# A change to a kernel

A Trainium2 kernel in raw Bass. Each change is traced through the code before it is run; then its result is given, and at the end why.

## The inputs

From the reference program:

~~~python
D_MODEL = 1024
BATCH = 1
SEQ = 512
DEPTH = 2
DEC_BATCH = 1
DEC_SEQ = 64
PAST_LEN = 256
CHUNK = 64
N_MIXERS = 2
N_LAYERS_A = (DEPTH + 1) // 2
N_LAYERS_B = DEPTH // 2
HEAD_DIM = 64
N_HEADS_A = 16
N_KV_A = 4
GQA_REP = N_HEADS_A // N_KV_A
N_IDX_HEADS = 8
IDX_DIM = 64
IDX_ROPE_DIM = 32
TOPK_CAP = 256
N_HEADS_B = 16
D_FF = -(-8 * D_MODEL // (3 * 256)) * 256
ROPE_THETA = 10000.0
QBLOCK = 128
EPS = 1e-6
FORGET_BIAS_MEAN = 3.0
A_WIDTHS = (N_HEADS_A * HEAD_DIM, N_KV_A * HEAD_DIM, N_KV_A * HEAD_DIM, N_IDX_HEADS * IDX_DIM, IDX_DIM, N_IDX_HEADS)
A_IN = sum(A_WIDTHS)
B_INNER = N_HEADS_B * HEAD_DIM
B_WIDTHS = (B_INNER, B_INNER, B_INNER, B_INNER, N_HEADS_B)
B_IN = sum(B_WIDTHS)
kernel_name = "dsa_fox_streaming_encoder_step"
_drawn_inputs = setup_inputs
def setup_inputs(seed: int = 0) -> dict:
    key = jax.random.key(seed)
    ks = jax.random.split(key, 24)
    def nrm(k, shape, s):
        return jax.random.normal(k, shape, jnp.float32) * s
    d = D_MODEL
    return {
        "x_prompt": nrm(ks[0], (BATCH, SEQ, d), 1.0),
        "x_sample": nrm(ks[1], (DEC_BATCH, DEC_SEQ, d), 1.0),
        "cache_a_k": nrm(ks[2], (N_LAYERS_A, DEC_BATCH, PAST_LEN, N_KV_A, HEAD_DIM), 1.0),
        "cache_a_v": nrm(ks[3], (N_LAYERS_A, DEC_BATCH, PAST_LEN, N_KV_A, HEAD_DIM), 1.0),
        "cache_a_kidx": nrm(ks[4], (N_LAYERS_A, DEC_BATCH, PAST_LEN, IDX_DIM), 1.0),
        "cache_b_k": nrm(ks[5], (N_LAYERS_B, DEC_BATCH, PAST_LEN, N_HEADS_B, HEAD_DIM), 1.0),
        "cache_b_v": nrm(ks[6], (N_LAYERS_B, DEC_BATCH, PAST_LEN, N_HEADS_B, HEAD_DIM), 1.0),
        "cache_b_logf": jax.nn.log_sigmoid(FORGET_BIAS_MEAN + nrm(ks[7], (N_LAYERS_B, DEC_BATCH, PAST_LEN, N_HEADS_B), 1.0)),
        "c_prompt": nrm(ks[8], (BATCH, d), 1.0),
        "c_sample": nrm(ks[9], (DEC_BATCH, d), 1.0),
        "w_ada": nrm(ks[10], (DEPTH, d, 6 * d), 0.5 * d ** -0.5),
        "b_ada": nrm(ks[11], (DEPTH, 6 * d), 0.01),
        "g_mix": 1.0 + nrm(ks[12], (DEPTH, d), 0.02),
        "g_ffn": 1.0 + nrm(ks[13], (DEPTH, d), 0.02),
        "w_in_a": nrm(ks[14], (N_LAYERS_A, d, A_IN), d ** -0.5),
        "w_out_a": nrm(ks[15], (N_LAYERS_A, N_HEADS_A * HEAD_DIM, d), (N_HEADS_A * HEAD_DIM) ** -0.5),
        "w_in_b": nrm(ks[16], (N_LAYERS_B, d, B_IN), d ** -0.5),
        "b_forget": FORGET_BIAS_MEAN + nrm(ks[17], (N_LAYERS_B, N_HEADS_B), 0.1),
        "w_out_b": nrm(ks[18], (N_LAYERS_B, B_INNER, d), B_INNER ** -0.5),
        "w_ffn_in": nrm(ks[19], (DEPTH, d, 2 * D_FF), d ** -0.5),
        "w_ffn_out": nrm(ks[20], (DEPTH, D_FF, d), D_FF ** -0.5),
        "w_ada_final": nrm(ks[21], (d, 2 * d), 0.5 * d ** -0.5),
        "b_ada_final": nrm(ks[22], (2 * d,), 0.01),
        "g_final": 1.0 + nrm(ks[23], (d,), 0.02),
    }
def setup_inputs(seed=0):
    import zlib
    import numpy as np
    out = dict(_drawn_inputs(seed))
    spreads = {}
    factors = {'cache_b_k': 4.822,
     'cache_b_v': 3.725,
     'cache_b_logf': 8.0,
     'b_ada': 3.345,
     'g_mix': 2.806,
     'g_ffn': 7.159,
     'b_ada_final': 4.275,
     'g_final': 3.028}
    for name, (base, spread) in spreads.items():
        noise = np.random.default_rng([zlib.crc32(name.encode()), seed]).standard_normal(out[name].shape)
        drawn = base * np.exp(spread * noise) if base else spread * noise
        out[name] = __import__('jax').numpy.asarray(drawn.astype(out[name].dtype))
    for name, factor in factors.items():
        out[name] = (out[name] * factor).astype(out[name].dtype)
    return out
~~~

## The kernel

This version passes the check below. Parts that the changes do not touch are left out, as marked.

~~~python
from contextlib import ExitStack
import numpy as np
import concourse.bass as bass
from concourse import mybir
from concourse.alu_op_type import AluOpType as ALU
F32 = mybir.dt.float32
F32R = mybir.dt.float32r
BF16 = mybir.dt.bfloat16
ACT = mybir.ActivationFunctionType
ds = bass.ds
P = 128
D = 1024
NP_, NS = 512, 64
TOK = NP_ + NS
HALF = TOK // 2
NB = 2 * P
PAST = 256
NK = NP_ + PAST + NS
HD = 64
KT = D // P
# ... lines 21 to 23 left out
DFF = 2816
HT = DFF // P // 2
# ... lines 26 to 40 left out
U_OA = U_Q + PAIRS
U_F0 = U_OA + KT
FFN_N = 2 * HT + KT
U_FG = U_F0 + 2 * FFN_N
# ... lines 45 to 51 stand in the diff
N_ALL = N_A + N_B
W_S1, W_A11, W_S2, W_S3, W_A12, W_S4, W_A22 = range(7)
# ... lines 54 to 60 stand in the diff
            for _ in range(7):
                slots.append(at % 5)
                at += 1
        assert slots[-1] == 4
    return slots
SLOTS = ring_slots()
def last_use(q):
    first = 0 if q < 7 * N_A else 7 * N_A
    uses = [p for p in range(first, q) if SLOTS[p] == SLOTS[q]]
    return uses[-1] if uses else None
def pool_lo(n, i):
# ... lines 72 to 80 stand in the diff
T_K0, T_V0 = 18, 22
T_ADA2 = 26
T_A = 27
T_ADA3 = T_A + 4 * PAIRS
# ... lines 85 to 89 left out
def norm_count(nz, h=0):
    return 2 * nz + h if nz else 1
def y_base(nz, h=0):
# ... lines 93 to 105 left out
    for half in (32, 16):
# ... lines 107 to 119 left out
def encoder_step(nc, i, o):
    ctx = ExitStack()
    with ctx:
        def sem(name):
            return ctx.enter_context(nc.semaphore(name))
        def sb(name, shape, dt=F32, scope=ctx):
            return scope.enter_context(nc.sbuf_tensor(name, shape, dt))
        x = sb("x", [P, KT, TOK])
        act_hi = sb("act_hi", [P, KT, TOK], F32R)
        act_lo = sb("act_lo", [P, KT, TOK], F32R)
# ... lines 130 to 143 left out
        ada_row = sb("ada_row", [P, 512])
        mods = sb("mods", [P, 112, 2])
# ... lines 146 to 153 left out
        dsh = sb("dsh", [P, 4, 3])
# ... lines 155 to 160 left out
        fo = sb("fo", [P, KT, TOK], scope=s)
# ... lines 162 to 169 left out
        hid_hi = sb("hid_hi", [P, HT, TOK], F32R, scope=s)
        hid_lo = sb("hid_lo", [P, HT, TOK], F32R, scope=s)
        sg = sb("sg", [P, TOK], scope=s)
        hf = sb("hf", [P, TOK], scope=s)
        sb("acc_pad", [P, 2 * TOK + TOK + 11], scope=s)
# ... lines 175 to 183 stand in the diff
        b.close()
# ... lines 185 to 192 stand in the diff
        s.close()
        qo = sb("qo", [P, PAIRS, TOK])
        a = ExitStack()
        kT4 = sb("kT4", [P, NG, NK], scope=a)
# ... lines 197 to 260 left out
        lin = ctx.enter_context(nc.psum_tensor("lin", [P, 2, 2, 512], F32))
        S = ctx.enter_context(nc.psum_tensor("S", [P, 2, 512], F32))
        T = ctx.enter_context(nc.psum_tensor("T", [P, 512], F32))
        O = ctx.enter_context(nc.psum_tensor("O", [P, 512], F32))
# ... lines 265 to 273 left out
        mm_done, mm_half, res_done = sem("mm_done"), sem("mm_half"), sem("res_done")
        lin_free = [sem("lin_free0"), sem("lin_free1")]
# ... lines 276 to 299 left out
        hidhi_done, hid_ready, silu_done = sem("hidhi_done"), sem("hid_ready"), sem("silu_done")
# ... lines 301 to 308 left out
        s_sum, ws_hi, ws_lo_p, ws_lo_v = sem("s_sum"), sem("ws_hi"), sem("ws_lo_p"), sem("ws_lo_v")
        sp_done, x1_done, sv_step, sg_done, hf_done = (
            sem("sp_done"), sem("x1_done"), sem("sv_step"), sem("sg_done"), sem("hf_done"))
        t_raw, th_done, tl_p, tl_v = sem("t_raw"), sem("th_done"), sem("tl_p"), sem("tl_v")
        y_free = [sem("y_free0"), sem("y_free1")]
        block = ctx.enter_context(nc.Block())
        def lin_u(u, cut=HALF):
            return lin[:, u % 2, :, :].rearrange("p b c -> p (b c)")[:, 512 - cut:512 - cut + TOK]
        def half_tok(h):
            return slice(0, NB) if h == 0 else slice(NB, TOK)
        def raw_block(n, i):
# ... lines 320 to 328 stand in the diff
        def ada_slot(n):
            return ada_raw[:, n % 4, :] if n % 4 < 2 else ada_qo[:, n % 4 - 2, :]
        def probs(pr, k, e):
            return pr[:, PR[k] + e * (k + 1) * P:PR[k] + (e + 1) * (k + 1) * P]
        def free_count(u):
            return u // 2 + 1
# ... lines 335 to 343 left out
        def _(sp):
# ... lines 345 to 388 left out
            def rope_swap(u):
                sp.wait_ge(lin_free[u % 2], free_count(u))
# ... lines 391 to 455 left out
            def ffn_sum_loads(layer, half, u0, first, behind):
                wi, wo = i["w_ffn_in"][layer], i["w_ffn_out"][layer]
                for t in range(HT):
                    for g in range(2):
                        c0 = (half * HT + t) * P + g * DFF
# ... lines 461 to 513 left out
            def pair_load(n):
                if n < 2:
                    sp.wait_ge(ada_acc, 2 * 4 * KT)
                else:
                    sp.wait_ge(ws_lo_p, pool_lo(n - 2, W_A22))
# ... lines 519 to 544 left out
                dst = o["y_p"][0, t * P:(t + 1) * P, :] if t < 4 else o["y_s"][0]
                sp.dma_start(dst[:, h * 512:(h + 1) * 512], y_tok[0:P if t < 4 else NS, j, :]).then_inc(y_sent, 16)
            sp.wait_ge(out_sent, 16 * N_OUT_A)
            sp.wait_ge(kv_sent, 16 * 4 * PAIRS)
# ... lines 549 to 555 stand in the diff
                    steps = steps[a * kt // 4:b * kt // 4]
                if some is not None:
                    steps = some
                if steps[0] == (0, 0):
                    pe.wait_ge(whi_done, per * it + u + 1)
                    if u >= 2:
                        pe.wait_ge(lin_free[u % 2], (per // 2) * it + u // 2)
                for p, t in steps:
                    if (p, t) == (1, 0):
                        pe.wait_ge(wlo_done, per * it + u + 1)
                    if ready is not None and p != 1:
                        have, base = ready[p // 2]
                        pe.wait_ge(have, base + t + 1)
# ... lines 569 to 575 stand in the diff
            def half_part(u, h, kt, m, hi, lo, steps, base=None, count=False):
                tok = half_tok(h)
                if steps[0] == (0, 0) and h == 0:
                    pe.wait_ge(whi_done, u + 1)
                    pe.wait_ge(lin_free[u % 2], u // 2)
# ... lines 581 to 588 left out
                if steps[-1] == (2, kt - 1):
                    if h == 1:
                        last.then_inc(mm_done, 1)
# ... lines 592 to 604 left out
            def first_units(u, m, nz, base):
# ... lines 606 to 611 left out
                for kt in range(KT):
                    half_part(u, 1, KT, m, act_hi, act_lo, [(0, kt)], base)
                    half_part(u + 1, 1, KT, P, act_hi, act_lo, [(0, kt)])
                for p in (1, 2):
                    half_part(u, 1, KT, m, act_hi, act_lo, steps[p * KT:(p + 1) * KT], base)
                    half_part(u + 1, 1, KT, P, act_hi, act_lo, steps[p * KT:(p + 1) * KT])
            def after_norm(u, m, base):
                for kt in range(KT):
                    lin_part(u, None, KT, m, act_hi, act_lo, ready=split_ready(base), some=[(0, kt)])
                    lin_part(u + 1, None, KT, P, act_hi, act_lo, some=[(0, kt)])
                for p, v, cols in ((1, u, m), (1, u + 1, P), (2, u, m), (2, u + 1, P)):
# ... lines 623 to 630 stand in the diff
            def ada_step(n):
                b, kt = n // KT, n % KT
                if b == 0:
                    pe.wait_ge(ada0_in[kt], 16)
# ... lines 635 to 638 left out
                for j in range(4):
                    last = nc.tensor.matmul(O[32 * j:32 * j + 32, 0:512], cs_w[:, kt, :],
# ... lines 641 to 687 left out
            def norm_sums(nz, h=0):
# ... lines 689 to 695 left out
                for t in norm_tiles(nz, h):
                    tok = slice(t * P, (t + 1) * P) if t < 4 else slice(TOK - P, TOK)
# ... lines 698 to 724 left out
            def idx_unit(n):
# ... lines 726 to 732 left out
                rows, tok, keys, nk = ((P, qt * P, 0, (qt + 1) * P) if qt else (NS, NP_, NP_, PAST + NS))
# ... lines 734 to 772 left out
            pe.wait_ge(lin_free[U_V % 2], free_count(U_V))
# ... lines 774 to 776 left out
            pe.wait_ge(lin_free[(U_V + 1) % 2], free_count(U_V + 1))
# ... lines 778 to 904 left out
            pe.wait_ge(lin_free[(U_OA - 2) % 2], free_count(U_OA - 2))
# ... lines 906 to 909 left out
            pe.wait_ge(lin_free[(U_OA - 1) % 2], free_count(U_OA - 1))
            pe.wait_ge(cache_in, 16 * 7)
            for n in range(4 * PAIRS):
                if n + 2 < 4 * PAIRS:
                    s_wait(n + 2)
                    sa_unit(n + 2)
                ta_unit(n)
                if n >= 1:
# ... lines 918 to 933 stand in the diff
                    last_units(u0 + KT - 2, kt, hi, lo, nz)
            def ffn_half(u0, nz, act_base, hid_base, begin, middle, after, late=None, nz_out=None):
                if nz is not None:
                    first_units(u0, P, nz, act_base)
                else:
                    begin(0)
                    linear(u0)
                    begin(1)
                    linear(u0 + 1)
# ... lines 943 to 946 left out
                out_linear(u0 + 2 * HT, HT, ((hid_ready, hid_base),) * 2, hid_hi, hid_lo, after=after, nz=nz_out,
                           late=late)
# ... lines 949 to 962 left out
            def product(n, i):
                q = 7 * n + i
                first = n in (0, N_A)
                u_last = U_F1 + 2 * FULL - 1 if n == 0 else U_F1B - 1
                pe.wait_ge(ws_hi, q + 1)
                if i == W_S1:
# ... lines 969 to 975 stand in the diff
                    if n >= 1:
                        pe.wait_ge(sv_step, step(n - 1, S_C11))
                if i == W_S2 and n >= 1:
                    pe.wait_ge(sv_step, step(n - 1, S_C12))
                if i == W_S3 and n >= 1:
                    pe.wait_ge(sv_step, step(n - 1, S_C21))
                if i == W_A12:
                    pe.wait_ge(x1_done, n + 1)
                if i == W_S4:
                    pe.wait_ge(sv_step, step(n, S_U1))
                if i == W_A22:
                    pe.wait_ge(sv_step, step(n, S_U2))
                if n == 0 and i in (W_S1, W_S2, W_S3, W_A22):
                    pe.wait_ge(th_done, {W_S1: 1, W_S3: 2, W_S2: 3, W_A22: 4}[i])
                bank = {W_S1: B3, W_A11: B1, W_S2: B2, W_S3: B4, W_A12: B1, W_S4: B2, W_A22: B4}[i]
                for p in range(3):
# ... lines 992 to 996 left out
                    if p == 2 and n == 0:
                        if i in (W_S1, W_S2):
                            pe.wait_ge(tl_p, 1 if i == W_S1 else 2)
                        if i in (W_S3, W_A22):
                            pe.wait_ge(tl_v, 1 if i == W_S3 else 2)
# ... lines 1002 to 1019 left out
            def k_tokens(half, par, kp, t, it=0, tper=0, per=0):
                t_use(t + half, it, tper)
                if half == 0:
                    pe.wait_ge(lin_free[kp % 2], (per // 2) * it + free_count(kp))
# ... lines 1024 to 1031 left out
            def v_tokens(half, vp, t, it=0, tper=0, per=0):
                if half == 0:
                    pe.wait_ge(lin_free[vp % 2], (per // 2) * it + free_count(vp))
# ... lines 1035 to 1062 left out
            def b_body(it, last_turn):
                for r in range(2):
                    nxt = not (last_turn and r == 1)
                    for k in range(4):
# ... lines 1067 to 1074 left out
                        if not (last_turn and r == 1 and k == 3):
                            k2, r2 = (k + 1) % 4, r + (k == 3)
                            ready = []
                            if k2 == 0:
                                ready = b_ready(U_B + 4 * r2, r2 % 2, 1 + r2 // 2, it, 8)
# ... lines 1080 to 1087 left out
                        for half in range(2 if nxt else 0):
# ... lines 1089 to 1092 left out
                            lin_part(u, 1 + half, KT, P, act_hi, act_lo, it, 8)
# ... lines 1094 to 1096 left out
            out_linear(U_OB, KT, split_ready(ACT_OB), act_hi, act_lo, [(p, KT - 1) for p in range(3)],
                       after_out_b, nz=3)
            first_units(U_F1, P, 3, ACT_N3)
            for u in range(U_F1 + 2, U_F1 + 2 * FULL):
                linear(u)
# ... lines 1102 to 1108 stand in the diff
            out_linear(U_F1B, HT, ((hid_ready, 3 * HT),) * 2, hid_hi, hid_lo, nz=4, pairs=N_ALL)
            def out_tile(j):
                h, t = j % 2, j // 2
                w = P if t < 4 else NS
# ... lines 1113 to 1115 left out
                if j == 2:
                    pe.wait_ge(lin_free[0], U_END // 2)
                if j == 4:
                    pe.wait_ge(lin_free[1], U_END // 2)
# ... lines 1120 to 1131 left out
        def _(act):
            A = nc.scalar.activation
            def split_hi(u, n, it=0, per=0):
                act.wait_ge(raw_in[u % 2], 16 * ((per // 2) * it + u // 2 + 1))
                if u >= 2:
                    act.wait_ge(mm_done, per * it + u - 1)
                A(w_hi[:, u % 2, 0:n], w_raw[:, u % 2, 0:n], ACT.Copy).then_inc(whi_done, 1)
            act.wait_ge(cs_zero, 1)
            act.wait_ge(t_free, 1)
            A(cs_w[:, :, 0:2], vecs[:, 112:128].rearrange("p (s k) -> p k s", s=2), ACT.Silu).then_inc(cs_done, 1)
# ... lines 1142 to 1148 left out
            def norm0():
                A(root[:, 5:6], eps[:, 0:1], ACT.Sqrt)
                act.wait_ge(ss_done, 1)
                A(root[:, 0:5], S[:, 0, 0:5], ACT.Sqrt, scale=1.0 / D, bias=eps[:, 0:1]).then_inc(root_done, 1)
# ... lines 1153 to 1160 left out
            def square_half(nz, m, h):
                act.wait_ge(res_done, 4 * (nz - 1) + 2 * h + m - KT + 3)
                act.wait_ge(ssq_done, ssq_base(nz) + m)
                tok = half_tok(h)
                A(sq[:, m % 2, tok], x[:, m, tok], ACT.Square).then_inc(sq_done, 1)
            def root_half(nz, h):
                act.wait_ge(ss_done, norm_count(nz, h))
                cols = slice(0, 2) if h == 0 else slice(2, 5)
                A(root[:, cols], S[:, 0, cols], ACT.Sqrt, scale=1.0 / D, bias=eps[:, 0:1]).then_inc(root_done, 1)
# ... lines 1170 to 1187 left out
            def ada_evac(b):
# ... lines 1189 to 1191 left out
                A(ada_row[:, :], O[:, :], ACT.Copy).then_inc(ada_row_done, 1)
# ... lines 1193 to 1196 left out
            N = KT * P
            norm0()
            def raw_evac(u):
                r = rope_of(u)
                act.wait_ge(mm_done, u + 1)
# ... lines 1202 to 1207 left out
                last.then_inc(lin_free[u % 2], 1)
            def v_evac(u):
                act.wait_ge(mm_done, u + 1)
# ... lines 1211 to 1214 left out
                A(vTb[:, :], lin_u(u), ACT.Copy).then_inc(lin_free[u % 2], 1)
# ... lines 1216 to 1229 left out
            def idx_relu(n):
# ... lines 1231 to 1235 left out
                A(rel[0:rows, n % 2, :, 0:nk], S[0:rows, :, 0:nk], ACT.Relu).then_inc(rel_done, 1)
# ... lines 1237 to 1305 left out
            def out_copy(n):
# ... lines 1307 to 1310 left out
                if k == 3:
                    act.wait_ge(pv_done, n + 1)
                    A(qo[:, pair, 0:NP_], O[:, :], ACT.Copy).then_inc(o_copied, 1)
# ... lines 1314 to 1324 left out
            def o_hi(first, end):
                if first == 0:
                    act.wait_ge(mm_done, U_OB)
                act.wait_ge(o_free, PAIRS + end)
                for kt in range(first, end):
                    A(act_hi[:, kt, :], qo[:, kt, :], ACT.Copy).then_inc(acthi_done, 1)
            def out_stage(u0, n, n_next, nz=None, after=None, late=None):
                def tile(r, it, per, cols):
                    split_hi(u0 + r + 1, cols, it, per)
                    if nz is not None:
                        act.wait_ge(lin_free[(u0 + r) % 2], (per // 2) * it + free_count(u0 + r))
# ... lines 1336 to 1351 left out
            def in_tile(u0, hid_base, j, u, it, per, n2=N, split=True, cut=HALF, begin=None):
                if split:
                    split_hi(u + 1, N, it, per)
                if begin is not None:
                    ada_evac(begin)
                act.wait_ge(mm_done, per * it + u + 1)
                if u != U_F0:
                    act.wait_ge(hid_ready, (per // 2) * it + hid_base + j)
# ... lines 1360 to 1368 stand in the diff
                with act.Fori(0, HT - 2) as it:
                    in_tile(u0, hid_base, 1, u0 + 2, it, 2)
                in_tile(u0, hid_base, HT - 1, u0 + 2 * HT - 2, 0, 0, HT * P)
                ada_evac(middle)
                out_stage(u0 + 2 * HT, HT * P, n_next, nz, after, late)
            def hi_part(n, i):
# ... lines 1375 to 1378 left out
                else:
                    act.wait_ge(mm_done, (U_F1 + 2 * FULL if n == 0 else U_F1B) - (SLOTS[q] < 2))
                if i in (W_A11, W_A12, W_A22):
                    if i == W_A11:
# ... lines 1383 to 1402 stand in the diff
                    A(T_hi[:, j, :, :], T_raw[:, j, :, :], ACT.Copy).then_inc(th_done, 1)
                else:
                    act.wait_ge(mm_done, U_F1 + 2 * FULL)
                    A(act_hi[:, 0:4, HALF:TOK], T4_raw[:, :, :], ACT.Copy).then_inc(th_done, 1)
            def pair_stage(n0, n1, u_out):
                for n in range(n0, n1):
                    if n > n0:
                        silu_c12(n - 1)
                    hi_part(n, W_A12)
# ... lines 1412 to 1426 left out
                    else:
                        act.wait_ge(sp_done, 7 * n + W_A12 + 1)
# ... lines 1429 to 1437 left out
            act.wait_ge(mm_done, U_FG + 1)
            A(zb[:, :], lin_u(U_FG, NB)[0:16, :], ACT.Identity, bias=bias_f[:, 0:1])\
                .then_inc(lin_free[U_FG % 2], 1)
            act.wait_ge(lin_free[U_FG % 2], free_count(U_FG))
# ... lines 1442 to 1447 left out
            def q_evac(par, u, it=0, per=0, cut=HALF):
                act.wait_ge(mm_done, per * it + u + 1)
                A(qS_b[:, par, :], lin_u(u, cut), ACT.Copy).then_inc(lin_free[u % 2], 1)
            def v_evac_b(u, it=0, per=0):
                act.wait_ge(mm_done, per * it + u + 1)
                A(vTb_b[:, :], lin_u(u), ACT.Copy).then_inc(lin_free[u % 2], 1)
            def g_evac(par, u, it=0, per=0):
                act.wait_ge(mm_done, per * it + u + 1)
                A(gsig[:, par, :], lin_u(u), ACT.Exp, scale=-1.0).then_inc(lin_free[u % 2], 1)
# ... lines 1457 to 1485 left out
            act.wait_ge(mm_done, U_B + 2)
            A(kS_b[:, 0, 0:NP_], lin_u(U_B + 1)[:, 0:NP_], ACT.Copy)
            A(kS_b[:, 0, NP_ + PAST:NK], lin_u(U_B + 1)[:, NP_:TOK], ACT.Copy)\
                .then_inc(lin_free[(U_B + 1) % 2], 1)
# ... lines 1490 to 1532 left out
                b_body(it, False)
            b_body(PAIRS // 2 - 1, True)
            o_hi(KT - 1, KT)
# ... lines 1536 to 1554 stand in the diff
                hi_part(N_A, i)
            pair_stage(N_A, N_ALL, U_F1B)
            out_stage(U_F1B, HT * P, 0, 4)
            square_half(4, KT - 2, 0)
# ... lines 1559 to 1561 left out
            shift_half(4, 0, fo, f_done)
# ... lines 1563 to 1575 left out
        def _(pool):
# ... lines 1577 to 1603 left out
            def rope(u):
# ... lines 1605 to 1610 left out
                raw, par = rawb[:, r % 2, :], permb[:, r % 2, :]
                TT(par, par, tables[:, 1, :], ALU.mult).then_inc(rope_step, 1)
                TT(raw, raw, tables[:, 0, :], ALU.mult).then_inc(rope_step, 1)
# ... lines 1614 to 1622 left out
                TT(dst, raw, par, ALU.add).then_inc(rope_done, 1)
            N = KT * P
# ... lines 1625 to 1640 left out
            def split_pair(pair):
# ... lines 1642 to 1644 left out
                TT(act_lo[:, pair, :], qo[:, pair, :], act_hi[:, pair, :].bitcast(F32), ALU.subtract).then_inc(olo_done, 1)
# ... lines 1646 to 1685 left out
            for kt in range(KT - 1):
                pool.wait_ge(acthi_done, ACT_OB + kt + 1)
                TT(act_lo[:, kt, :], qo[:, kt, :], act_hi[:, kt, :].bitcast(F32), ALU.subtract).then_inc(act_ready, 1)
# ... lines 1689 to 1691 left out
            def lo_part(n, i):
                q = 7 * n + i
                pool.wait_ge(ws_hi, q + 1)
                raw = raw_block(n, i) if i in (W_A11, W_A12, W_A22) else sum_block(i)
                TT(ring(w_lo, q), raw, ring(w_hi, q).bitcast(F32), ALU.subtract).then_inc(ws_lo_p, 1)
            def t_lo(j):
                pool.wait_ge(th_done, 1 if j == 0 else 3)
                pool.wait_ge(t_raw, 3 if j == 0 else 4)
                TT(T_lo[:, j, :, :], T_raw[:, j, :, :], T_hi[:, j, :, :].bitcast(F32), ALU.subtract)\
                    .then_inc(tl_p, 1)
# ... lines 1702 to 1720 left out
        def _(dve):
# ... lines 1722 to 1803 left out
            def rope_idx(u):
# ... lines 1805 to 1809 left out
                raw, par = rawb[0:rows, r % 2, :], permb[0:rows, r % 2, :]
# ... lines 1811 to 1868 left out
            def max_unit(k, n, it, per, pr, ps, bias, bias_s, bank):
                dve.wait_ge(s_done, per * it + n + 1)
                tick(n % 8)
                nk, c0 = (k + 1) * P, 384 if k == 0 else 0
# ... lines 1873 to 1948 left out
            V.tensor_tensor(act_lo[:, PAIRS - 1, :], qo[:, PAIRS - 1, :], act_hi[:, PAIRS - 1, :].bitcast(F32),
                            ALU.subtract).then_inc(olo_done, 1)
            def residual_tile(u0, gate, r, it=0, per=0):
                u = u0 + r
                m = per * it + r
                dve.wait_ge(mm_done, per * it + u + 1)
# ... lines 1955 to 1959 left out
                last.then_inc(lin_free[u % 2], 1)
# ... lines 1961 to 1964 left out
            def residual_half(u0, gate, nz, m, h):
# ... lines 1966 to 1968 left out
                else:
                    dve.wait_ge(mm_done, u + 1)
# ... lines 1971 to 1974 left out
            def tick_free(u, c):
                V.memset(cell[:, c:c + 1], 0.0).then_inc(lin_free[u % 2], 1)
# ... lines 1977 to 1991 left out
            def ffn_tile(u0, hid_base, it, cut=HALF):
                dve.wait_ge(mm_done, 2 * it + u0 + 2)
                dve.wait_ge(lin_free[u0 % 2], it + free_count(u0))
                V.tensor_tensor(hf[:, :], sg[:, :], lin_u(u0 + 1, cut), ALU.mult).then_inc(lin_free[(u0 + 1) % 2], 1)
                dve.wait_ge(hidhi_done, it + hid_base + 1)
                V.tensor_tensor(hid_lo[:, ds(it, 1), :].rearrange("p a c -> p (a c)"), hf[:, :],
                                hid_hi[:, ds(it, 1), :].rearrange("p a c -> p (a c)").bitcast(F32), ALU.subtract)\
                    .then_inc(hid_ready, 1)
            def ada_sums(k):
# ... lines 2001 to 2004 left out
                for e in range(2):
                    dst, raw = acc[:, b % 2, e, :], ada_raw[:, k % 2, :]
                    if kt == 0:
                        V.tensor_scalar(dst, raw, cs_w[:, 0, e:e + 1], None, ALU.mult).then_inc(ada_acc, 1)
# ... lines 2009 to 2062 left out
            def k_evac(par, u, it=0, per=0):
                dve.wait_ge(mm_done, per * it + u + 1)
                V.tensor_copy(kS_b[:, par, 0:NP_], lin_u(u)[:, 0:NP_])
                V.tensor_copy(kS_b[:, par, NP_ + PAST:NK], lin_u(u)[:, NP_:TOK])\
                    .then_inc(lin_free[u % 2], 1)
            def gate(par, u, it=0, per=0):
                dve.wait_ge(lin_free[u % 2], (per // 2) * it + free_count(u))
# ... lines 2070 to 2079 left out
            def b_body(it, last_turn):
                for r in range(2):
                    nxt = not (last_turn and r == 1)
                    for k in range(4):
# ... lines 2084 to 2096 left out
                        if k == 0:
# ... lines 2098 to 2100 left out
                            V.tensor_tensor(qo[:, ds(pair, 1), NP_:TOK].rearrange("p a c -> p (a c)"), T[:, 0:NS],
                                            gsig[:, r, NP_:TOK], ALU.mult).then_inc(t_free, 1)
                        gate_piece(r, k + 1, it)
                        if k == 3:
                            dve.wait_ge(gsig_step, 12 * it + 6 * r + 6)
                            dve.wait_ge(pv_done, 8 * it + n + 1)
                            V.tensor_tensor(qo[:, ds(pair, 1), 0:NP_].rearrange("p a c -> p (a c)"), O[:, :],
                                            gsig[:, r, 0:NP_], ALU.mult).then_inc(o_free, 1)
# ... lines 2109 to 2123 left out
            V.tensor_tensor(act_lo[:, KT - 1, :], qo[:, KT - 1, :], act_hi[:, KT - 1, :].bitcast(F32), ALU.subtract)\
                .then_inc(act_ready, 1)
            for m in range(KT - 2):
                residual_tile(U_OB, 64, m)
                if m == 0:
                    ada_mods(6, T_ADA[6])
                    multiplier(4, T_ADA[6])
# ... lines 2131 to 2158 stand in the diff
                    dve.wait_ge(th_done, 2)
                    V.tensor_tensor(T_lo[:, 2, :, :], T_raw[:, 2, :, :], T_hi[:, 2, :, :].bitcast(F32),
                                    ALU.subtract).then_inc(tl_v, 1)
                else:
                    dve.wait_ge(th_done, 4)
                    V.tensor_tensor(act_lo[:, 0:4, HALF:TOK], T4_raw[:, :, :], act_hi[:, 0:4, HALF:TOK].bitcast(F32),
                                    ALU.subtract).then_inc(tl_v, 1)
            def s_add(n, i):
                a11, a12, a21, a22 = [ada_raw[:, n % 2, c * Q4:(c + 1) * Q4] for c in range(4)]
                if i == W_S1:
                    dve.wait_ge(pair_in[n % 2], 32 * (n // 2 + 1))
                    if n >= 1:
                        dve.wait_ge(ws_lo_v, vec_lo(n - 1, W_S1))
                    ins = V.tensor_tensor(sum_block(i), a21, a22, ALU.add)
                elif i == W_S2:
                    dve.wait_ge(s_sum, 4 * n + 1)
                    ins = V.tensor_tensor(sum_block(i), sum_block(W_S1), a11, ALU.subtract)
                elif i == W_S3:
                    ins = V.tensor_tensor(sum_block(i), a11, a21, ALU.subtract)
                else:
                    dve.wait_ge(s_sum, 4 * n + 2)
                    if n >= 1:
                        dve.wait_ge(ws_lo_v, vec_lo(n - 1, W_S4))
                    ins = V.tensor_tensor(sum_block(i), a12, sum_block(W_S2), ALU.subtract)
                ins.then_inc(s_sum, 1)
            def lo_part(n, i):
                q = 7 * n + i
                dve.wait_ge(ws_hi, q + 1)
                V.tensor_tensor(ring(w_lo, q), sum_block(i), ring(w_hi, q).bitcast(F32), ALU.subtract)\
# ... lines 2188 to 2200 stand in the diff
                    if n >= 1:
                        dve.wait_ge(sv_step, step(n - 1, S_C21))
                if which == S_U3:
                    dve.wait_ge(hid_ready, 2 * HT + FULL + n)
                if own:
                    dve.wait_ge(sv_step, step(n, own))
                V.tensor_tensor(out, in0, in1, ALU.add).then_inc(sv_step, 1)
# ... lines 2208 to 2218 stand in the diff
                    if n > n0:
                        combine(n - 1, S_C21)
                    if n + 1 < n1:
                        s_add(n + 1, W_S1)
                    if n > n0:
                        gate_pair(n - 1)
                    lo_part(n, W_S4)
                    if n > n0:
                        hid_lo_pair(n - 1)
                    combine(n, S_U1)
                    if n + 1 < n1:
                        s_add(n + 1, W_S2)
                    if n == 0:
# ... lines 2232 to 2238 stand in the diff
                    if n + 1 < n1:
                        s_add(n + 1, W_S3)
                        s_add(n + 1, W_S4)
                    combine(n, S_C12)
# ... lines 2243 to 2255 stand in the diff
                if m == KT - 2:
                    for i in (W_S1, W_S2, W_S3, W_S4):
                        s_add(N_A, i)
                    lo_part(N_A, W_S1)
            pair_stage(N_A, N_ALL)
# ... lines 2261 to 2312 left out
~~~

## The check

Each version is built for the chip and then run in the instruction-level simulator with its race detector on. The run must end, and the outputs must be finite and agree with the reference within bounds. A version can fail by a data race, a semaphore race, a deadlock, NaN or inf, wrong values, a read of memory that it has not written, or a refusal by the build. The simulator fills memory that was never written with NaN and refuses most reads of bytes that still belong to an earlier tile. The race detector takes semaphore waits and drains, with what follows from them, as order. Queue order serves between TensorE's matmuls and transposes, except in the row-tile case below; on another engine it does not order a compute instruction's write after an earlier compute instruction's read, whatever the distance. It also counts as data races, when nothing orders them, two engines on one PSUM bank and 32-partition quadrant, reads included; two matmuls from different row tiles of one tiling mode into one bank and quadrant; and two Pool instructions in which different Q7 cores both read or both write the same 16 partitions, the cores being counted from each operand's start partition. A wait on an engine's compute instruction covers its earlier compute instructions. Most reads of SBUF or PSUM bytes last written under another tensor's name are refused, padding included.

## Change 1, to the kernel above

~~~diff
--- before.py
+++ after.py
@@ -45,7 +45,7 @@
 U_B = U_FG + 1
 U_OB = U_B + 4 * PAIRS
 U_F1 = U_OB + KT
-FULL = 2
+FULL = 3
 U_F1B = U_F1 + 2 * FULL + KT
 U_END = U_F1B + KT
 N_A, N_B = HT - FULL, HT
@@ -54,7 +54,7 @@
 Q4 = 512
 def ring_slots():
     slots = []
-    for count, skips in ((N_A, (2, 4)), (N_B, (2, 4, 6))):
+    for count, skips in ((N_A, (2, 3, 5, 6)), (N_B, (2, 4, 6))):
         at = 0
         for n in range(count):
             at += n in skips
@@ -72,9 +72,11 @@
     return 5 * n + {W_A11: 1, W_S2: 2, W_S3: 3, W_A12: 4, W_A22: 5}[i]
 def vec_lo(n, i):
     return 2 * n + {W_S1: 1, W_S4: 2}[i]
-S_U1, S_U2, S_U3, S_C22, S_C11, S_C12, S_C21 = range(1, 8)
+S_U1, S_U2, S_U3, S_C11, S_C12, S_C21 = range(1, 7)
 def step(n, which):
-    return 7 * n + which
+    return 6 * n + which
+def hid_slot(half, tile):
+    return tile if half else (tile + HT - FULL) % HT
 T_ROWS, T_X, T_KC, T_KIC, T_ADA0 = 0, 2, 12, 14, 15
 T_KIW = 16
 T_ADA1 = 17
@@ -175,9 +177,10 @@
         acc = sb("acc", [P, 2, 2, 2048], scope=s)
         s.close()
         s = ExitStack()
-        sb("pair_pad", [P, 2 * HT * TOK + 2 * TOK], scope=s)
-        s_tmp = sb("s_tmp", [P, 3, Q4], scope=s)
-        sb("pair_pad2", [P, 3 * TOK + 11 - 3 * Q4], scope=s)
+        sb("pair_pad", [P, 2 * HT * TOK], scope=s)
+        Z = sb("Z", [P, 6, HALF], scope=s)
+        s_tmp = sb("s_tmp", [P, 2, Q4], scope=s)
+        sb("pair_pad2", [P, 2 * TOK + 11 - 2 * Q4], scope=s)
         T_hi = sb("T_hi", [P, 3, 4, HALF], F32R, scope=s)
         b = ExitStack()
         T_raw = sb("T_raw", [P, 3, 4, HALF], scope=b)
@@ -185,8 +188,6 @@
         T_lo = sb("T_lo", [P, 3, 4, HALF], F32R, scope=s)
         T4_raw = sb("T4_raw", [P, 4, HALF], scope=s)
         x1 = sb("x1", [P, HALF], scope=s)
-        u1 = sb("u1", [P, HALF], scope=s)
-        u2 = sb("u2", [P, HALF], scope=s)
         s.close()
         s = ExitStack()
         ada_qo = sb("ada_qo", [P, 2, 2048], scope=s)
@@ -320,9 +321,12 @@
             c = {W_A11: 0, W_A12: 1, W_A22: 3}[i] * Q4
             return ada_raw[:, n % 2, c:c + Q4]
         def sum_block(i):
-            return ada_row[:, :] if i == W_S4 else s_tmp[:, {W_S1: 0, W_S2: 1, W_S3: 2}[i], :]
+            return {W_S1: T[:, :], W_S4: O[:, :], W_S2: s_tmp[:, 0, :], W_S3: s_tmp[:, 1, :]}[i]
+        def pair_slot(n):
+            return hid_slot(0, n + FULL) if n < N_A else hid_slot(1, n - N_A)
         def ring(w, q):
             return w[:, :, :].rearrange("p a c -> p (a c)")[:, SLOTS[q] * Q4:(SLOTS[q] + 1) * Q4]
+        hP = S[:, :, :].rearrange("p b c -> p (b c)")[:, 0:TOK]
         B3, B2, B1, B4 = lin[:, 0, 0, 0:HALF], lin[:, 0, 1, 0:HALF], lin[:, 1, 0, 0:HALF], lin[:, 1, 1, 0:HALF]
         def ada0_slot(kt):
             return ada0_mid[:, :] if kt == 2 else ada0_tail[:, kt - 3, :] if 3 <= kt < 6 else ada_raw[:, kt % 2, :]
@@ -549,7 +553,7 @@
             sp.wait_ge(y_sent, 16 * 10)
         @block.tensor
         def _(pe):
-            def lin_part(u, part, kt, m, hi, lo, it=0, per=0, ready=None, some=None):
+            def lin_part(u, part, kt, m, hi, lo, it=0, per=0, ready=None, some=None, at=None):
                 steps = [(p, t) for p in range(3) for t in range(kt)]
                 if part is not None:
                     a, b = ((0, 6), (6, 9), (9, 12), (0, 4), (4, 8), (8, 12))[part]
@@ -569,7 +573,7 @@
                     w = (w_lo if p == 1 else w_hi)[:, u % 2, t * m:(t + 1) * m]
                     for h in range(2):
                         tok = slice(h * HALF, (h + 1) * HALF)
-                        last = nc.tensor.matmul(lin_u(u)[0:m, tok], w, (lo if p == 2 else hi)[:, t, tok],
+                        last = nc.tensor.matmul(lin_u(u)[0:m, tok], w, (lo if p == 2 else hi)[:, at(t) if at else t, tok],
                                                 start=(p == 0 and t == 0), stop=(p == 2 and t == kt - 1))
                 if steps[-1] == (2, kt - 1):
                     last.then_inc(mm_done, 1)
@@ -623,8 +627,8 @@
                     lin_part(v, 3 + p, KT, cols, act_hi, act_lo, ready=split_ready(base) if v == u else None)
             def split_ready(base):
                 return (acthi_done, base), (act_ready, base)
-            def linear(u, kt=KT, m=P, it=0, per=0, ready=None, hi=act_hi, lo=act_lo):
-                lin_part(u, None, kt, m, hi, lo, it, per, ready)
+            def linear(u, kt=KT, m=P, it=0, per=0, ready=None, hi=act_hi, lo=act_lo, at=None):
+                lin_part(u, None, kt, m, hi, lo, it, per, ready, at=at)
             def t_use(n, it=0, per=0):
                 if n >= 1:
                     pe.wait_ge(t_free, per * it + n)
@@ -918,16 +922,16 @@
                     pva_unit(n - 1)
             pva_unit(4 * PAIRS - 1)
             pe.wait_ge(o_free, PAIRS)
-            def out_linear(u0, kt, ready, hi, lo, rest=None, after=None, nz=None, late=None, pairs=0):
+            def out_linear(u0, kt, ready, hi, lo, rest=None, after=None, nz=None, late=None, pairs=0, at=None):
                 for r in range(2):
                     if pairs:
                         pe.wait_ge(sv_step, step(pairs - 1, S_C21 if r else S_C12))
-                    lin_part(u0 + r, None, kt, P, hi, lo, ready=ready if r == 0 else None, some=rest if r == 0 else None)
+                    lin_part(u0 + r, None, kt, P, hi, lo, ready=ready if r == 0 else None, some=rest if r == 0 else None, at=at)
                     if after is not None:
                         after(r)
                 with pe.Fori(0, KT // 2 - (1 if nz is None else 2)) as it:
                     for r in range(2):
-                        linear(u0 + 2 + r, kt, P, it, 2, None, hi, lo)
+                        linear(u0 + 2 + r, kt, P, it, 2, None, hi, lo, at)
                 if late is not None:
                     late()
                 if nz is not None:
@@ -969,7 +973,7 @@
                     if first:
                         pe.wait_ge(lin_free[(u_last - 1) % 2], free_count(u_last - 1))
                     if n >= 1:
-                        pe.wait_ge(sv_step, step(n - 1, S_C22))
+                        pe.wait_ge(sv_step, step(n - 1, S_U3))
                 if i == W_A11:
                     if first:
                         pe.wait_ge(lin_free[u_last % 2], free_count(u_last))
@@ -1102,7 +1106,7 @@
             for n in range(N_A):
                 for i in range(7):
                     product(n, i)
-            out_linear(U_F1 + 2 * FULL, HT, ((hid_ready, 2 * HT),) * 2, hid_hi, hid_lo, pairs=N_A)
+            out_linear(U_F1 + 2 * FULL, HT, ((hid_ready, 2 * HT),) * 2, hid_hi, hid_lo, pairs=N_A, at=lambda k: hid_slot(0, k))
             for n in range(N_A, N_ALL):
                 for i in range(7):
                     product(n, i)
@@ -1360,9 +1364,7 @@
                 A(sg[:, :], lin_u(u, cut), ACT.Silu).then_inc(lin_free[u % 2], 1)
                 split_hi(u + 2, n2, it, per)
                 act.wait_ge(lin_free[(u + 1) % 2], (per // 2) * it + free_count(u + 1))
-                if u == U_F1:
-                    act.wait_ge(t_raw, 4)
-                A(hid_hi[:, ds(it + j, 1), :], hf[:, :].rearrange("p (a c) -> p a c", a=1), ACT.Copy)\
+                A(hid_hi[:, ds(it + (hid_slot(0, j) if u0 == U_F1 else j), 1), :], hf[:, :].rearrange("p (a c) -> p a c", a=1), ACT.Copy)\
                     .then_inc(hidhi_done, 1)
             def ffn_half(u0, hid_base, n_next, middle, nz=None, ahead=False, begin=None, after=None, late=None):
                 in_tile(u0, hid_base, 0, u0, 0, 0, split=not ahead, cut=NB if ahead else HALF, begin=begin)
@@ -1383,20 +1385,21 @@
                         act.wait_ge(pair_in[n % 2], 32 * (n // 2 + 1))
                     A(ring(w_hi, q), raw_block(n, i), ACT.Copy).then_inc(ws_hi, 1)
                 else:
-                    act.wait_ge(s_sum, 4 * n + {W_S1: 1, W_S2: 2, W_S3: 3, W_S4: 4}[i])
+                    act.wait_ge(s_sum, 4 * n + {W_S1: 2, W_S2: 2, W_S3: 3, W_S4: 4}[i])
                     A(ring(w_hi, q), sum_block(i), ACT.Copy).then_inc(ws_hi, 1)
             def silu_c11(n):
                 act.wait_ge(sv_step, step(n, S_C11))
-                A(sg[:, 0:HALF], sg[:, 0:HALF], ACT.Silu).then_inc(sg_done, 1)
+                act.wait_ge(hid_ready, 2 * HT + FULL + n)
+                A(hP[:, 0:HALF], Z[:, 0, :], ACT.Silu).then_inc(sg_done, 1)
             def silu_c12(n):
                 act.wait_ge(sv_step, step(n, S_C12))
-                A(sg[:, HALF:TOK], sg[:, HALF:TOK], ACT.Silu).then_inc(sg_done, 1)
+                A(hP[:, HALF:TOK], Z[:, 1, :], ACT.Silu).then_inc(sg_done, 1)
             def x1_copy(n):
                 act.wait_ge(sp_done, 7 * n + W_A11 + 1)
                 A(x1[:, :], B1, ACT.Copy).then_inc(x1_done, 1)
             def hid_hi_pair(n):
                 act.wait_ge(hf_done, n + 1)
-                A(hid_hi[:, (n + FULL) % HT, :], hf[:, :], ACT.Copy).then_inc(hidhi_done, 1)
+                A(hid_hi[:, pair_slot(n), :], hP, ACT.Copy).then_inc(hidhi_done, 1)
             def t_hi(j):
                 act.wait_ge(t_raw, {0: 1, 2: 2, 1: 3, 3: 4}[j])
                 if j < 3:
@@ -1536,19 +1539,21 @@
             act.wait_ge(kv_sent, 16 * 4 * PAIRS)
             out_stage(U_OB, N, N, 3)
             in_tile(U_F1, 2 * HT, 0, U_F1, 0, 0, split=False, cut=NB)
-            u = U_F1 + 2
-            split_hi(u + 1, N)
+            split_hi(U_F1 + 3, N)
             for j in (0, 2, 1):
                 t_hi(j)
+            in_tile(U_F1, 2 * HT, 1, U_F1 + 2, 0, 0, split=False)
+            u = U_F1 + 4
+            split_hi(u + 1, N)
             act.wait_ge(mm_done, u + 1)
-            act.wait_ge(hid_ready, 2 * HT + 1)
+            act.wait_ge(hid_ready, 2 * HT + 2)
             A(sg[:, :], lin_u(u), ACT.Silu).then_inc(lin_free[u % 2], 1)
             hi_part(0, W_S1)
             hi_part(0, W_A11)
+            act.wait_ge(lin_free[(u + 1) % 2], free_count(u + 1))
+            A(hid_hi[:, hid_slot(0, 2), :], hf[:, :], ACT.Copy).then_inc(hidhi_done, 1)
             hi_part(0, W_S2)
             hi_part(0, W_S3)
-            act.wait_ge(lin_free[(u + 1) % 2], free_count(u + 1))
-            A(hid_hi[:, 1, :], hf[:, :], ACT.Copy).then_inc(hidhi_done, 1)
             pair_stage(0, N_A, U_F1 + 2 * FULL)
             out_stage(U_F1 + 2 * FULL, HT * P, 0)
             for i in (W_S1, W_A11, W_S2, W_S3):
@@ -2131,28 +2136,28 @@
             norm_halves(U_OB, 64, 3, ACT_N3)
             def t_sub(out, in0, s0, in1):
                 return V.scalar_tensor_tensor(out, in0, s0, in1, ALU.add, ALU.subtract)
-            def t_parts():
+            def t_part(j):
                 cut, end = NP_ - HALF, HALF
                 raw = [T_raw[:, j, :, :] for j in range(3)] + [T4_raw[:, :, :]]
                 sh = SHIFT[3]
-                V.tensor_tensor(raw[0][:, :, 0:cut], fo[:, 0:4, HALF:NP_], fo[:, 0:4, 0:cut], ALU.subtract)
+                if j == 0:
+                    V.tensor_tensor(raw[0][:, :, 0:cut], fo[:, 0:4, HALF:NP_], fo[:, 0:4, 0:cut], ALU.subtract)
+                if j == 1:
+                    dve.wait_ge(t_raw, 1)
+                if j == 3:
+                    dve.wait_ge(t_raw, 3)
                 for t in range(4):
-                    last = t_sub(raw[0][:, t, cut:end], fo[:, t, NP_:TOK], dsh[:, t, 0:1], fo[:, t, cut:end])
-                last.then_inc(t_raw, 1)
-                for t in range(4):
-                    for c0, c1, st in ((0, cut, 0), (cut, end, 1)):
-                        last = t_sub(raw[2][:, t, c0:c1], fo[:, 4 + t, HALF + c0:HALF + c1], dsh[:, t, 1 + st:2 + st],
-                                     fo[:, t, HALF + c0:HALF + c1])
-                last.then_inc(t_raw, 1)
-                dve.wait_ge(t_raw, 1)
-                for t in range(4):
-                    for c0, c1, st in ((0, cut, 0), (cut, end, 1)):
-                        last = t_sub(raw[1][:, t, c0:c1], fo[:, 4 + t, HALF + c0:HALF + c1],
-                                     mods[:, sh + 4 + t, st:st + 1], raw[0][:, t, c0:c1])
-                last.then_inc(t_raw, 1)
-                dve.wait_ge(t_raw, 3)
-                for t in range(4):
-                    last = t_sub(raw[3][:, t, :], fo[:, 4 + t, 0:HALF], mods[:, sh + 4 + t, 0:1], raw[1][:, t, :])
+                    if j == 3:
+                        last = t_sub(raw[3][:, t, :], fo[:, 4 + t, 0:HALF], mods[:, sh + 4 + t, 0:1], raw[1][:, t, :])
+                    for c0, c1, st in ((0, cut, 0), (cut, end, 1)) if j < 3 else ():
+                        late = slice(HALF + c0, HALF + c1)
+                        if j == 1:
+                            last = t_sub(raw[1][:, t, c0:c1], fo[:, 4 + t, late], mods[:, sh + 4 + t, st:st + 1],
+                                         raw[0][:, t, c0:c1])
+                        elif j == 2:
+                            last = t_sub(raw[2][:, t, c0:c1], fo[:, 4 + t, late], dsh[:, t, 1 + st:2 + st], fo[:, t, late])
+                        elif st == 1:
+                            last = t_sub(raw[0][:, t, c0:c1], fo[:, t, late], dsh[:, t, 0:1], fo[:, t, c0:c1])
                 last.then_inc(t_raw, 1)
             def t_lo(j):
                 if j == 2:
@@ -2188,13 +2193,13 @@
                     .then_inc(ws_lo_v, 1)
             def combine(n, which):
                 out, in0, in1, product, own = {
-                    S_U1: (u1[:, :], x1[:, :], B2, W_S2, 0),
-                    S_U2: (u2[:, :], u1[:, :], B4, W_S3, S_U1),
-                    S_U3: (sg[:, HALF:TOK], u1[:, :], B3, W_S1, S_U1),
-                    S_C22: (hf[:, HALF:TOK], u2[:, :], B3, W_S1, S_U2),
-                    S_C11: (sg[:, 0:HALF], x1[:, :], B1, W_A12, 0),
-                    S_C12: (sg[:, HALF:TOK], sg[:, HALF:TOK], B2, W_S4, S_U3),
-                    S_C21: (hf[:, 0:HALF], u2[:, :], B4, W_A22, S_U2)}[which]
+                    S_U1: (Z[:, 4, :], x1[:, :], B2, W_S2, 0),
+                    S_U2: (Z[:, 5, :], Z[:, 4, :], B4, W_S3, S_U1),
+                    S_U3: (Z[:, 1:4:2, :], Z[:, 4:6, :],
+                           lin[:, 0, 0:1, 0:HALF].broadcast_to([P, 2, HALF]), W_S1, S_U2),
+                    S_C11: (Z[:, 0, :], x1[:, :], B1, W_A12, 0),
+                    S_C12: (Z[:, 1, :], Z[:, 1, :], B2, W_S4, S_U3),
+                    S_C21: (Z[:, 2, :], Z[:, 5, :], B4, W_A22, S_U2)}[which]
                 dve.wait_ge(sp_done, 7 * n + product + 1)
                 if which == S_U1:
                     dve.wait_ge(x1_done, n + 1)
@@ -2208,11 +2213,11 @@
             def gate_pair(n):
                 dve.wait_ge(sg_done, 2 * n + 2)
                 dve.wait_ge(sv_step, step(n, S_C21))
-                V.tensor_tensor(hf[:, :], sg[:, :], hf[:, :], ALU.mult).then_inc(hf_done, 1)
+                V.tensor_tensor(hP, hP, Z[:, 2:4, :].rearrange("p a c -> p (a c)"), ALU.mult).then_inc(hf_done, 1)
             def hid_lo_pair(n):
                 dve.wait_ge(hidhi_done, 2 * HT + FULL + n + 1)
-                j = (n + FULL) % HT
-                V.tensor_tensor(hid_lo[:, j, :], hf[:, :], hid_hi[:, j, :].bitcast(F32), ALU.subtract)\
+                j = pair_slot(n)
+                V.tensor_tensor(hid_lo[:, j, :], hP, hid_hi[:, j, :].bitcast(F32), ALU.subtract)\
                     .then_inc(hid_ready, 1)
             def pair_stage(n0, n1):
                 for n in range(n0, n1):
@@ -2232,7 +2237,6 @@
                         t_lo(3)
                     combine(n, S_U2)
                     combine(n, S_U3)
-                    combine(n, S_C22)
                     if n + 1 < n1:
                         lo_part(n + 1, W_S1)
                     combine(n, S_C11)
@@ -2243,13 +2247,30 @@
                 combine(n1 - 1, S_C21)
                 gate_pair(n1 - 1)
                 hid_lo_pair(n1 - 1)
-            t_parts()
-            ffn_tile(U_F1, 2 * HT, 0, NB)
-            for i in (W_S1, W_S2, W_S3, W_S4):
+            def full_gate(t, cut=HALF):
+                u = U_F1 + 2 * t
+                dve.wait_ge(mm_done, u + 2)
+                dve.wait_ge(lin_free[u % 2], free_count(u))
+                V.tensor_tensor(hf[:, :], sg[:, :], lin_u(u + 1, cut), ALU.mult).then_inc(lin_free[(u + 1) % 2], 1)
+            def full_lo(t):
+                j = hid_slot(0, t)
+                dve.wait_ge(hidhi_done, 2 * HT + t + 1)
+                V.tensor_tensor(hid_lo[:, j, :], hf[:, :], hid_hi[:, j, :].bitcast(F32), ALU.subtract)                    .then_inc(hid_ready, 1)
+            t_part(0)
+            full_gate(0, NB)
+            t_part(2)
+            full_lo(0)
+            t_part(1)
+            t_part(3)
+            t_lo(2)
+            full_gate(1)
+            for i in (W_S1, W_S2, W_S3):
                 s_add(0, i)
-            t_lo(2)
+            full_lo(1)
+            s_add(0, W_S4)
             lo_part(0, W_S1)
-            ffn_tile(U_F1, 2 * HT, 1)
+            full_gate(2)
+            full_lo(2)
             pair_stage(0, N_A)
             for m in range(KT):
                 residual_tile(U_F1 + 2 * FULL, 88, m)
~~~

### Trace

1. The hunks in order.
 - `FULL` goes 2 to 3, so `N_A` = 8 and `N_B` = 11. `ring_slots` gets new skips.
 - `step` has six counts per pair, and `hid_slot` is new.
 - Layout: `Z` [P,6,288] is new, `s_tmp` shrinks to two blocks, and `u1`, `u2` go.
 - `sum_block` moves S1 to PSUM `T` and S4 to PSUM `O`. `pair_slot` is new, and `hP` lies in PSUM `S`.
 - PE: `at` remaps the hidden tile, and W_S1 now waits for `S_U3`.
 - ACT: the `t_raw` wait goes, `hi_part` S1 waits for `s_sum` 4n+2, Silu writes `hP`, and the start sequence has three full tiles.
 - DVE: `t_part(j)`, `combine`, `gate_pair`, `hid_lo_pair`, `full_gate`, `full_lo`, and a new start order.

2. Counts. `assert slots[-1] == 4`: N_A gives 56-1+4 = 59, and 59 % 5 = 4. N_B gives 77-1+3 = 79, again 4. Skips are at least seven uses apart, so at most one falls inside any span of five; `last_use` recomputes the previous use. There is no skip at n = 7, so the tail still runs through consecutive slots.

3. Layout. `pair_pad` + `Z` + `s_tmp` + `pair_pad2` = 22·576 + 1728 + 1024 + (1152+11-1024). That is 22·576 + 5·576 + 11, equal to the old 24·576 + 1536 + 3·576 + 11 - 1536. `T_hi` does not move. `Z[0:2]` lies on `sg`, `Z[2:4]` on `hf`, and `Z[4:6]` on bytes that `s_tmp` held before. Is any byte read under the wrong name? `Z[4]` is written by U1, `Z[5]` by U2, `Z[1]` and `Z[3]` by U3, `Z[0]` by C11 and `Z[2]` by C21, each before its reader. `sg` and `hf` are not printed as read after the full tiles.

4. Tile slots. `hid_slot(0, t)` = (t+8) % 11: tiles 0, 1, 2 go to 8, 9, 10. `pair_slot(0)` = hid_slot(0, 3) = 0, and `pair_slot(7)` = 7. The `at` lambda reads tile t from the same slot, and `hid_ready` counts 2·11+t+1 arrive in tile order. Second half: slot n-8 for tile n-8, base 3·HT; pair 8 raises `hid_ready` to 34 = 33+1. Consistent.

5. Does dropping `act.wait_ge(t_raw, 4)` let `hid_hi` overwrite `fo` while `t_part` reads it? `fo` has 8 tiles of TOK, and the first full tiles now avoid slots 0 to 7. The lines fixing `fo`'s address relative to `hid_hi` are left out. Slot 0 is written by `hid_hi_pair(0)`, behind `hf_done`, which DVE raises after all four parts. With a shared base this is clean.

6. Start order, for deadlock. DVE does part 0 (`t_raw` 1), gate 0, part 2 (2), lo 0, part 1 (3), part 3 (4), `t_lo(2)`, gate 1. ACT finishes tile 0 with gate 0's `lin_free`, then runs t_hi 0, 2, 1 on `t_raw` 1, 2, 3, then Silu of tile 1. `t_lo(2)` needs `th_done` 2, already on its way. Unit U_F1+5 needs `lin_free` from gate 1, which needs ACT's tile 1 Silu; that needs `hid_ready` 23 from lo 0. ACT's tile 2 needs 24 from `full_lo(1)`, which precedes S4. `hi_part(0, W_S1)` needs `s_sum` 2, issued before it; `lo_part(0, W_S1)` then releases gate 2, and ACT copies hid slot 10 before S2. No cycle here.

7. Write after read on DVE for `hf`: `full_lo(0)` reads it, `full_gate(1)` writes it. Gate 1 waits `lin_free` from the Silu, which itself waited `hid_ready` 23, so lo 0 is covered. Tile 2 is the same with 24. In place `T_lo` on `T_raw`: Pool's `t_lo(0)` waits `t_raw` 3 and `t_lo(1)` waits 4, so parts 1 and 3 have read their inputs.

8. `T` as S1 block. DVE writes it (`s_sum` 4n+1) and reads it for S2 (4n+2). ACT reads it only at 4n+2, so the two engines do not meet in the bank. DVE `lo_part` waits `ws_hi`; the next S1 write waits `ws_lo_v`. `O`: DVE writes it (4n+4), ACT reads it, then DVE's lo part reads it, and the next write waits `vec_lo(n-1, W_S4)`. Pool's lo parts cover A11, S2, S3, A12, A22, hence never PSUM, which the Trainium skill's PSUM page forbids to GpSimd. S2 and S3 blocks stay in SBUF.

9. Could the raised S1 wait deadlock mid loop? DVE does `s_add(n+1, W_S2)` after `combine(n, S_U1)`, which needs `x1_copy(n)`. ACT issues hi parts in q order because `ws_hi` is counted, so S1 of n+1 follows A22 of n. Product A12(n) needs `x1_done`. ACT's exact position of `x1_copy` is left out; product order puts it naturally ahead of the next pair's S1.

10. `combine` S_U3: out `Z[:, 1:4:2, :]` [P,2,288], in0 `Z[:, 4:6, :]`, in1 bank B3 broadcast over 2. It gives u1+B3 in `Z[1]` and u2+B3 in `Z[3]`, the old U3 and C22. One input is PSUM, which the Trainium skill's PSUM page allows. Its own wait is `S_U2`, which covers U1 too. W_S1 of the next pair waits `S_U3`, the only B3 reader. Increments run U1, U2, U3, C11, C12, C21 = 6n+1..6n+6, in issue order.

11. Reuse of `Z`. U3(n) waits `hid_ready` 25+n, so pair n-1's gate, ACT Silu reads and lo are over before `Z[0]` to `Z[3]` are rewritten. U1(n) follows product S2(n), whose earlier S1 waited U3(n-1). U2(n) waits U1(n), issued after C21(n-1).

12. `hP` in `S`: ACT Silu writes after `hid_ready` 25+n, so after DVE's `hid_lo_pair(n-1)`. `gate_pair` waits `sg_done` 2n+2, the ACT copy waits `hf_done`, and DVE lo waits `hidhi_done`. ACT and DVE alternate. Norm 3's sums in `S` are consumed before units U_F1 finish; norm 4's follow the first out unit's matmuls, which need `hid_ready`. Both gate and lo have one PSUM input.

13. Weighing. No fault follows from the printed lines. The riskiest new access is the shared PSUM bank `T`, closed by the `s_sum` 4n+2 wait in `hi_part`; next is `hid_hi` against `fo`, avoided by slots 8 to 10. What remains open are the left-out lines: the `fo` offset, the ACT order and the loads for two more units. The forecast is a pass.

Verdict before the run: it passes the check (chance of passing: 76 in 100).

### Result

The version passed the check. It also gave the right result on a Trainium2 chip.

## Why change 1 passed

A near version failed with a data race:

~~~text
PsumBankConflict: PSUM bank conflict (core 0): DVE READ(T) and the earlier Activation READ(T) both use PSUM bank 6, partitions 0-31, and nothing orders them: the earlier instruction is Activation instruction #758 and engine DVE is only synchronized with Activation instructions through #755.
Prior Instruction I-10916 : ACT Activation wait:S[s_sum]>=5 out=[dt.float32r@w_hi_set+1024:[[2816, 128], [1, 512]]] in=[dt.float32@T_set:[[512, 128], [1, 512]], 0, 1, 0] func=ActivationFunctionType.Copy  update:S[ws_hi]++1
[cut]
~~~

From that version to this one:

~~~diff
--- before.py
+++ after.py
@@ -1386,5 +1386,5 @@
                     A(ring(w_hi, q), raw_block(n, i), ACT.Copy).then_inc(ws_hi, 1)
                 else:
-                    act.wait_ge(s_sum, 4 * n + {W_S1: 1, W_S2: 2, W_S3: 3, W_S4: 4}[i])
+                    act.wait_ge(s_sum, 4 * n + {W_S1: 2, W_S2: 2, W_S3: 3, W_S4: 4}[i])
                     A(ring(w_hi, q), sum_block(i), ACT.Copy).then_inc(ws_hi, 1)
             def silu_c11(n):
~~~

The easiest place to break is the S1 block. `sum_block` now returns `T[:, :]` for W_S1, which is PSUM, and two engines read it. DVE reads it in `s_add` for W_S2, which raises `s_sum` to 4n+2. ACT reads it in `hi_part`.

The line that keeps them apart is `act.wait_ge(s_sum, 4 * n + {W_S1: 2, ...}[i])`: ACT starts after DVE's S2 read is complete. DVE's later read in `lo_part` waits for `ws_hi`, and the next write of `T` waits for `ws_lo_v`.

The near version differs in that value alone, W_S1: 1. Its message shows `S[s_sum]>=5`, which is 4·1+1, so n = 1: ACT's Copy from `T` and a DVE read of `T` share bank 6, unordered. The DVE instruction is not named; likely it is the W_S2 subtraction.

The rule comes from the message and the stated check, and the Trainium skill's PSUM page agrees: two engines on one bank and quadrant collide, reads included. In the kernel before the change, W_S1: 1 was safe because the block lay in `s_tmp`, in SBUF, where two reads do not conflict. The near version on a chip is not run.

The trace in hindsight. The forecast was right. Step 8 decided it: "ACT reads it only at 4n+2, so the two engines do not meet in the bank", which is the very line by which the near version differs.

Three steps rested on left-out lines: step 5 on the offset of `fo`, step 9 on the position of `x1_copy` ("product order puts it naturally ahead"), and step 12 on when norm 3's sums in `S` are consumed. The pass, in the simulator and on the chip, settles those doubts for this version, as well as the loads for the two added units.

To carry over. When a block read by two engines moves from SBUF to PSUM, check that every pair of reads from different engines is ordered by a wait, since reads that were harmless in SBUF conflict on one bank and quadrant.
